# A change to a kernel

A Trainium2 kernel in raw Bass. Each change is traced through the code before it is run; then its result is given, and at the end why.

## The inputs

From the reference program:

~~~python
D_MODEL = 1024
BATCH = 1
SEQ = 512
DEPTH = 2
N_A_LAYERS = DEPTH // 2
N_B_LAYERS = DEPTH - N_A_LAYERS
HEAD_DIM = 64
SB_HEADS = D_MODEL // HEAD_DIM
NSA_HEADS = D_MODEL // HEAD_DIM
NSA_KV_GROUPS = 4
NSA_HPG = NSA_HEADS // NSA_KV_GROUPS
CMP_LEN = 32
CMP_STRIDE = 16
CMP_HIDDEN = 256
SEL_LEN = 64
SEL_TOPK = 16
WINDOW = 512
D_FF = 4 * D_MODEL
ROPE_THETA = 500000.0
ROT_DIM = HEAD_DIM // 4
Q_BLOCK = 128
NORM_EPS = 1e-5
NEG = -1e30
FORCED_SCORE = 1e6
DEPTH_2 = 1
MIX_WIDTH = D_MODEL
SWA_Q_HEADS = 8
SWA_KV_HEADS = 2
SWA_GROUP = SWA_Q_HEADS // SWA_KV_HEADS
WINDOW_2 = 128
BLOCK = 128
DIFF_HEADS = 4
DIFF_VDIM = 2 * HEAD_DIM
SWA_Q_COLS = SWA_Q_HEADS * HEAD_DIM
SWA_KV_COLS = SWA_KV_HEADS * HEAD_DIM
DIFF_QK_COLS = DIFF_HEADS * 2 * HEAD_DIM
DIFF_V_COLS = DIFF_HEADS * DIFF_VDIM
IN_COLS = SWA_Q_COLS + 2 * SWA_KV_COLS + 2 * DIFF_QK_COLS + DIFF_V_COLS
SWA_OUT = SWA_Q_HEADS * HEAD_DIM
DIFF_OUT = DIFF_HEADS * DIFF_VDIM
MEM_LEN = 256
CROSS_HEADS = 4
def setup_inputs(seed=0):
    out = dict(first_inputs(seed))
    for name, value in second_inputs(seed + 1).items():
        if name != "x":
            out[name + "_2"] = value
    return out
def setup_inputs(seed=0):
    import zlib
    import numpy as np
    out = dict(_drawn_inputs(seed))
    spreads = {}
    factors = {'kv_norm': 8.0,
     'nsa_gate_b': 4.53,
     'g_mix_2': 4.641,
     'sinks_2': 8.0,
     'lambda_q1_2': 6.379,
     'lambda_k1_2': 4.569,
     'lambda_k2_2': 4.039,
     'g_diff_2': 5.433,
     'g_cross_2': 8.0,
     'g_mem_2': 8.0,
     'g_mlp_2': 10.011,
     'g_final_2': 8.33}
    for name, (base, spread) in spreads.items():
        noise = np.random.default_rng([zlib.crc32(name.encode()), seed]).standard_normal(out[name].shape)
        drawn = base * np.exp(spread * noise) if base else spread * noise
        out[name] = __import__('jax').numpy.asarray(drawn.astype(out[name].dtype))
    for name, factor in factors.items():
        out[name] = (out[name] * factor).astype(out[name].dtype)
    return out
~~~

## The kernel

This version passes the check below. Parts that the changes do not touch are left out, as marked.

~~~python
import concourse.bass as bass
from concourse import mybir
from concourse.alu_op_type import AluOpType as ALU
from contextlib import ExitStack
import numpy as np
F32 = mybir.dt.float32
F32R = mybir.dt.float32r
I32 = mybir.dt.int32
ACT = mybir.ActivationFunctionType
AXL = mybir.AxisListType
P = 128
S = 512
D = 1024
KT = D // P
QT = S // P
MEM = 256
HD = 64
BLK = 256
CH = 4
NCMP = 31
NCP = 32
EPS = 1e-5
NEG = -1e30
BIG = 3e38
# ... lines 25 to 40 left out
QOFF = {3: 0, 2: 512, 0: 896, 1: 1024}
KOFF = {0: 0, 1: 512, 3: 896, 2: 1024}
CW = 1280
def build_program(nc, dram, out, upto=None):
    b = FIRST
    last_block = NBLK if upto is None else upto
    with ExitStack() as ctx:
        base = [(nc.sbuf_base + 63) // 64 * 64]
        def place(name, shape, dt=F32, at=None):
            size = 4 * int(np.prod(shape[1:]))
            size = (size + 31) // 32 * 32
            if at is None:
                at = base[0]
                base[0] += size
            return nc.alloc_sbuf_tensor_at(name, shape, dt, offset=at)
        def sem(name):
            return ctx.enter_context(nc.semaphore(name))
        KB = 1024
        x = place("x_res", [P, KT, S])
        HOFF = base[0]
# ... lines 61 to 67 left out
        AOFF = base[0]
        base[0] += 48 * KB
        NOFF = base[0]
        nrm = place("nrm", [P, 2, S])
        rstd = place("rstd", [P, S])
        XOFF = base[0]
        v_slc = place("v_slc", [P, QT, 256])
        v_win = place("v_win", [P, QT, 256])
# ... lines 76 to 88 stand in the diff
        sinT = place("sinT", [P, S])
        gain = place("gain", [P, len(GAINS), KT])
        gate_b = place("gate_b", [P, 48])
        sinks = place("sinks", [P, 8])
        nsink = place("nsink", [P, 8])
        cpos = place("cpos", [P, 2, 16])
        w2c = place("w2c", [P, 2, 2, HD])
        anyv = place("anyv", [P, 4])
# ... lines 97 to 100 left out
        stat_max, stat_nm, stat_sum, stat_rc, stat_fac, stat_sink = (small[:, :, k, :] for k in range(6))
# ... lines 102 to 120 left out
        q_rot = place("q_rot", [P, KT, S], at=AOFF + 16 * KB)
        probs = place("probs", [P, 2, CW], at=HOFF)
        probsT = place("probsT", [P, 2, CW], at=HOFF + 10 * KB)
        nq_rot = place("nq_rot", [P, 2, S], at=HOFF + 20 * KB)
        nq_plain = place("nq_plain", [P, 2, S], at=HOFF + 24 * KB)
        nk_slc = place("nk_slc", [P, S], at=HOFF + 28 * KB)
        nk_win = place("nk_win", [P, S], at=HOFF + 30 * KB)
        nv_slc = place("nv_slc", [P, QT, HD], at=NOFF)
# ... lines 129 to 136 stand in the diff
        va = place("va", [P, QT, P], at=AOFF + 26 * KB)
        vd = place("vd", [P, QT, 512], at=AOFF + 28 * KB)
        ka_dup = place("ka_dup", [P, 2, S], at=AOFF + 36 * KB)
        od = place("od", [P, 4, S], at=AOFF + 40 * KB)
        aq_s = place("aq_s", [P, 2, S], at=HOFF + 20 * KB)
        ak_s = place("ak_s", [P, S], at=HOFF + 24 * KB)
        av_s = place("av_s", [P, QT, HD], at=NOFF)
        dq_s = place("dq_s", [P, S], at=HOFF + 26 * KB)
# ... lines 145 to 153 left out
        ps = ctx.enter_context(nc.psum_tensor("ps", [P, 8, S], F32))
        flat = ps[:, :, :].rearrange("p a b -> p (a b)")
        sc = flat[:, 0:3 * S]
        pt = flat[:, 3 * S:6 * S]
# ... lines 158 to 162 left out
        out_stored, shifted, dup_k, dup_a = sem("out_stored"), sem("shifted"), sem("dup_k"), sem("dup_a")
        sq_ready, sq_used, std_ready, rstd_ready = sem("sq_ready"), sem("sq_used"), sem("std_ready"), sem("rstd_ready")
        y_ready, hhi_ready, h_ready, xn_ready = sem("y_ready"), sem("hhi_ready"), sem("h_ready"), sem("xn_ready")
        relu_ready, hid_y, hid_hi, hid_ready = sem("relu_ready"), sem("hid_y"), sem("hid_hi"), sem("hid_ready")
        (b_qk, b_v, z_done, zs_ready, nabs_ready, e_ready, l_ready, sp_ready, cum_done, arg_ready, a_ready, bpv_done,
         bhi_done, blo_done) = (sem("b_" + n) for n in ("qk", "v", "z", "zs", "nabs", "e", "l", "sp", "cum", "arg", "a",
                                                       "pv", "hi", "lo"))
        (st_qk, st_v, s_done, mx_ready, nm_ready, p_ready, esink_ready, den_ready, rc_ready, fac_ready, pn_ready, t_done,
         pt_copied, pv_done, ohi_done, olo_done) = (sem("s_" + n) for n in (
             "qk", "v", "s", "mx", "nm", "p", "esink", "den", "rc", "fac", "pn", "t", "ptc", "pv", "ohi", "olo"))
        b_added, b_hi, b_split, half_ready, cgel, cexp, ccmp, ccmp_done = (sem("c_" + n) for n in (
            "add", "bhi", "bsplit", "half", "gel", "exp", "cmp", "done"))
        rope_mm, rope_a, rope_b, rope_ready = sem("rope_mm"), sem("rope_a"), sem("rope_b"), sem("rope_ready")
        gsum, gexp, g_ready, lam_s, lam_e, consts_ready = sem("gsum"), sem("gexp"), sem("g_ready"), sem("lam_s"), sem("lam_e"), sem("consts_ready")
        trig_v, trig_a = sem("trig_v"), sem("trig_a")
        dsq, dsum, dstd, drstd, dy, dhi, dlo = (sem("d_" + n) for n in ("sq", "sum", "std", "rstd", "y", "hi", "lo"))
        def wait(eng, s, value):
            if not isinstance(value, int) or value > 0:
# ... lines 181 to 186 stand in the diff
        for i, (name, src, n, at, mode) in enumerate([
                ("mix0", x, S, 0, "split"), ("mlp0", x, S, b["mlp0"], "split"), ("kv", x, S, b["kv"], "split"),
                ("mix1", x, S, b["q"], "split"), ("mlp1", x, S, b["mlp1"], "split"), ("final1", x, S, b["in"], "place"),
                ("mix2", x, S, b["in"], "split"), ("mem", mem, MEM, b["ckv"], "split"), ("cross", x, S, b["cq"], "split"),
                ("mlp2", x, S, b["mlp2"], "split"), ("final2", x, S, NBLK, "place")]):
            NORMS[name] = dict(i=i, s=splits, pl=places, src=src, n=n, at=at, mode=mode, g=GAINS.index(name))
            splits += mode == "split"
            places += mode == "place"
        def tensor_norm(pe, name):
            k = NORMS[name]
            wait(pe, std_ready, k["i"])
            wait(pe, tile_free, 4 + 2 * k["at"])
# ... lines 199 to 211 left out
            wait(act, tile_free, 4 + 2 * k["at"])
# ... lines 213 to 221 left out
                wait(act, tile_done, 2 * k["at"])
# ... lines 223 to 277 left out
        def tensor_block_T(pe, blk, par, r_hi, r_lo, n, ready=None, tiles=(0, 1)):
# ... lines 279 to 288 left out
        def tensor_block_N(pe, blk, par, plan):
            pe.wait_ge(split_ready, blk + 1)
            for j, parts in plan:
                pe.wait_ge(tile_free, 2 * blk + j + 1)
                for tt, c0, cn, at in parts:
                    for k in range(KT):
                        mm = three(pe, ps[:, 2 * par + j, at:at + cn], h_hi[:, k, tt * P:tt * P + P],
# ... lines 296 to 302 left out
        def tensor_linear_T(pe, first, n, r_hi, r_lo, tokens=S, ready=None):
# ... lines 304 to 309 left out
        def vector_linear(dve, first, n, evacuate):
            def step(i, u):
                next_split(dve, "vector", first, i, u)
                for j in (0, 1):
                    dve.wait_ge(tile_done, 2 * (first + 2 * i + u) + j + 1)
                    evacuate(i, u, j, 2 * ((first + u) % 2) + j).then_inc(tile_free, 1)
# ... lines 316 to 364 left out
        def vector_mlp(dve, m):
            first = b["mlp%d" % m]
            def body(c):
                for q in range(8):
# ... lines 369 to 371 left out
                    for j in (0, 1):
                        bank = ps[:, 2 * ((first + q) % 2) + j, :]
                        dve.wait_ge(tile_done, 2 * blk + j + 1)
                        if q >= 4:
                            t = 2 * (q - 4) + j
                            dve.tensor_tensor(x[:, t, :], bank, x[:, t, :], ALU.add).then_inc(tile_free, 1)
# ... lines 378 to 381 left out
                        wait(dve, hid_ready, n)
                        dve.scalar_tensor_tensor(out=hid_buf[:, 0, :], in0=bank, scalar=0.0, in1=relu_buf[:, t % 2, :],
                                                 op0=ALU.max, op1=ALU.mult).then_inc(tile_free, 1)
                        dve.wait_ge(tile_free, 2 * blk + j + 5)
                        dve.wait_ge(hid_hi, n + 1)
                        dve.tensor_tensor(o_lo[:, t, :], hid_buf[:, 0, :], f32(o_hi[:, t, :]), ALU.subtract).then_inc(hid_ready, 1)
            chunk_steps(dve, first, body)
        relu_buf = place("relu_buf", [P, 2, S], at=NOFF)
        hid_buf = place("hid_buf", [P, 1, S], at=NOFF + 4 * KB)
# ... lines 391 to 412 stand in the diff
            def z(it, u):
                n = 2 * it + u
                r = slice(HD * u, HD * u + HD)
                pe.wait_ge(b_qk, it + 1)
                wait(pe, zs_ready, n)
                for j in range(QT):
                    mm = pe.matmul(sc[:, KOFF[j]:KOFF[j] + S - P * j], sb_ks[r, P * j:P * j + P], sb_qs[r, P * j:S],
                                   start=True, stop=True)
                mm.then_inc(z_done, 1)
            def cum(it, u):
                n = 2 * it + u
                pe.wait_ge(sp_ready, n + 1)
                wait(pe, arg_ready, n)
                for j in range(QT):
                    for i in range(j, QT):
                        mm = pe.matmul(pt[:, KOFF[j] + P * (i - j):KOFF[j] + S - P * j], upper[:, :] if i == j else ones[:, :],
                                       spl[:, KOFF[i]:KOFF[i] + S - P * i], start=(i == j), stop=(i == QT - 1))
                mm.then_inc(cum_done, 1)
            def pv(it, u):
                n = 2 * it + u
                pe.wait_ge(a_ready, n + 1)
                pe.wait_ge(b_v, it + 1)
                wait(pe, blo_done, n)
                for j in range(QT):
# ... lines 437 to 443 stand in the diff
                act.wait_ge(nabs_ready, n + 1)
                act.activation(soft[:, :], soft[:, :], ACT.Exp).then_inc(e_ready, 1)
                act.wait_ge(e_ready, n + 1)
                act.activation(soft[:, :], soft[:, :], ACT.Ln, bias=1.0).then_inc(l_ready, 1)
            def weights(it, u):
                n = 2 * it + u
                act.wait_ge(arg_ready, n + 1)
                act.activation(stick[:, u, :], stick[:, u, :], ACT.Exp).then_inc(a_ready, 1)
            def high(it, u):
                n = 2 * it + u
# ... lines 454 to 465 stand in the diff
                                                   op0=ALU.mult, op1=ALU.min)
                ins.then_inc(zs_ready, 1)
                dve.wait_ge(zs_ready, n + 1)
                dve.scalar_tensor_tensor(out=soft[:, :], in0=zs[:, u, :], scalar=-1.0, in1=zs[:, u, :], op0=ALU.mult,
                                         op1=ALU.min).then_inc(nabs_ready, 1)
            def argument(it, u):
                n = 2 * it + u
                dve.wait_ge(cum_done, n + 1)
                wait(dve, bpv_done, n - 1)
                dve.tensor_tensor(stick[:, u, :], zs[:, u, :], pt[:, 0:CW], ALU.subtract).then_inc(arg_ready, 1)
            def softplus(it, u):
                n = 2 * it + u
                dve.wait_ge(l_ready, n + 1)
                wait(dve, cum_done, n)
                dve.scalar_tensor_tensor(out=spl[:, :], in0=zs[:, u, :], scalar=0.0, in1=soft[:, :], op0=ALU.max,
                                         op1=ALU.add).then_inc(sp_ready, 1)
            def low(it, u):
                n = 2 * it + u
# ... lines 484 to 502 stand in the diff
        def scores_causal(q, k):
            return [(sc[:, QOFF[t]:QOFF[t] + P * (t + 1)], q[:, P * t:P * t + P], k[:, 0:P * (t + 1)], True, True) for t in range(QT)]
        def turns_causal(par):
            return [(pt[:, KOFF[j] + P * (t - j):KOFF[j] + P * (t - j) + P], probs[:, par, QOFF[t] + P * j:QOFF[t] + P * j + P])
                    for j in range(QT) for t in range(j, QT)]
        def values_causal(o, v, par, first, last):
# ... lines 509 to 537 stand in the diff
        def swa_units():
            units = []
            for g in range(4):
                r = slice(HD * (g % 2), HD * (g % 2) + HD)
                par = g % 2
                o = ps[r, 6 + g % 2, :]
                scores, regions, turns, values = [], [], [], []
                for t in range(QT):
# ... lines 546 to 553 left out
                units.append(dict(par=par, head=g, branch=0, opens=True, closes=True, bank=6 + g % 2, rows=r, scores=scores,
                                  regions=regions, turns=turns, copy=(P, 7 * P), values=values))
            return units
        def diff_units():
            units = []
            for c in range(2):
                r = slice(HD * c, HD * c + HD)
                units.append(dict(par=c, head=0, branch=c, opens=(c == 0), closes=(c == 1), bank=6, rows=slice(0, P),
                                  scores=scores_causal(dq_s[r, :], dk_s[r, :]),
                                  regions=[(t, QOFF[t], P * (t + 1), m_causal[:, S - P * (t + 1):S]) for t in range(QT)],
                                  turns=turns_causal(c), copy=(P, CW),
                                  values=values_causal(ps[:, 6, :], lambda j: dv_s[:, j, :], c, c == 0, c == 1)))
            return units
        def cross_units():
            units = []
            for u in range(2):
                scores, values = [], []
# ... lines 571 to 574 left out
                for mt in range(2):
                    for j in range(2):
                        values.append((ps[:, 6 + mt, :], cv_s[:, j, MEM * u + P * mt:MEM * u + P * mt + P],
                                       probsT[:, u, S * j:S * j + S], j == 0, j == 1))
                units.append(dict(par=u, head=u, branch=0, opens=True, closes=True, bank=None, rows=slice(0, P), scores=scores,
                                  regions=[(t, MEM * t, MEM, None) for t in range(QT)],
                                  turns=[(pt[:, S * j + P * t:S * j + P * t + P], probs[:, u, MEM * t + P * j:MEM * t + P * j + P])
# ... lines 582 to 587 stand in the diff
                                        ("diff", 4, diff_units(), HD ** -0.5), ("cross", 2, cross_units(), MEM ** -0.5)]:
            closes = sum(u["closes"] for u in units)
            ATT[name] = dict(n0=n0, o0=o0, i0=i0, its=its, units=units, scale=scale, closes=closes)
            n0 += its * len(units)
            o0 += its * closes
            i0 += its
        def unit_no(a, it, v):
            return a["n0"] + len(a["units"]) * it + v
        def output_no(a, it, v):
            return a["o0"] + a["closes"] * it + sum(u["closes"] for u in a["units"][:v])
        def tensor_attention(pe, name):
            a = ATT[name]
            U = a["units"]
            def scores(it, v):
                if v == 0:
                    pe.wait_ge(st_qk, a["i0"] + it + 1)
                wait(pe, mx_ready, unit_no(a, it, v))
                for o, l, r, first, last in U[v]["scores"]:
                    mm = pe.matmul(o, l, r, start=first, stop=last)
                mm.then_inc(s_done, 1)
            def turn(it, v):
                pe.wait_ge(pn_ready, unit_no(a, it, v) + 1)
                wait(pe, pt_copied, unit_no(a, it, v))
                for o, i in U[v]["turns"]:
                    mm = pe.transpose(o, i, ident[:, :])
                mm.then_inc(t_done, 1)
            def values(it, v):
                pe.wait_ge(pt_copied, unit_no(a, it, v) + 1)
                if v == 0:
                    pe.wait_ge(st_v, a["i0"] + it + 1)
                if U[v]["opens"]:
                    back = 1 if name in ("nsa", "swa") else 0
                    wait(pe, olo_done, output_no(a, it, v) - back)
# ... lines 621 to 632 stand in the diff
                act.activation(probsT[0:rows, U[v]["par"], 0:width], pt[0:rows, 0:width], ACT.Copy).then_inc(pt_copied, 1)
# ... lines 634 to 639 stand in the diff
                    sk = sinks[:, bass.ds(h, 1)] if not isinstance(h, int) else sinks[:, h:h + 1]
                    for t in range(QT):
                        ins = act.activation(stat_sink[:, par, t:t + 1], stat_nm[:, par, t:t + 1], ACT.Exp, bias=sk)
                for t, at, w, mask in U[v]["regions"]:
                    ins = act.activation(probs[:, par, at:at + w], probs[:, par, at:at + w], ACT.Exp,
                                         bias=stat_nm[:, par, t:t + 1], accum_out=stat_sum[:, par, t:t + 1])
                ins.then_inc(p_ready, 1)
            def high(it, v):
                if not U[v]["closes"]:
                    return
                act.wait_ge(pv_done, unit_no(a, it, v) + 1)
                r = U[v]["rows"]
                if name == "nsa":
                    ins = act.activation(o_hi[r, 2 * it + U[v]["head"] // 2, :], ps[r, U[v]["bank"], :], ACT.Copy)
                elif name == "swa":
                    ins = act.activation(o_hi[r, 2 * it + U[v]["head"] // 2, :], ps[r, U[v]["bank"], :], ACT.Copy)
                elif name == "diff":
                    ins = act.activation(od[:, it, 0:S // 2], ps[:, 6, 0:S // 2], ACT.Copy)
                else:
# ... lines 659 to 665 stand in the diff
            def largest(it, v):
                n = unit_no(a, it, v)
# ... lines 668 to 673 stand in the diff
                        dve.tensor_scalar(probs[:, par, at:at + w], sc[:, at:at + w], a["scale"], None, ALU.mult)
                        ins = dve.tensor_reduce(stat_max[:, par, t:t + 1], sc[:, at:at + w], AXL.X, ALU.max)
                    else:
                        ins = dve.tensor_tensor_reduce(probs[:, par, at:at + w], sc[:, at:at + w], mask, a["scale"], -BIG,
                                                       ALU.add, ALU.max, stat_max[:, par, t:t + 1])
                ins.then_inc(mx_ready, 1)
                dve.wait_ge(mx_ready, n + 1)
                if name == "swa":
                    h = 4 * it + U[v]["head"]
                    sk = nsink[:, bass.ds(h, 1)] if not isinstance(h, int) else nsink[:, h:h + 1]
                    dve.tensor_scalar(stat_nm[:, par, :], stat_max[:, par, :], -1.0, sk, ALU.mult, ALU.min).then_inc(nm_ready, 1)
                else:
                    dve.tensor_scalar(stat_nm[:, par, :], stat_max[:, par, :], -a["scale"] if name == "cross" else -1.0, None,
                                      ALU.mult).then_inc(nm_ready, 1)
# ... lines 688 to 693 stand in the diff
                    dve.tensor_tensor(stat_sum[:, par, :], stat_sum[:, par, :], stat_sink[:, par, :], ALU.add).then_inc(den_ready, 1)
                    dve.wait_ge(den_ready, n - a["n0"] + 1)
                dve.reciprocal(stat_rc[:, par, :], total[:, par, :]).then_inc(rc_ready, 1)
# ... lines 697 to 720 stand in the diff
            def low(it, v):
                if not U[v]["closes"]:
                    return
                r = U[v]["rows"]
                dve.wait_ge(ohi_done, output_no(a, it, v) + 1)
                if name in ("nsa", "swa"):
                    t = 2 * it + U[v]["head"] // 2
                    ins = dve.tensor_tensor(o_lo[r, t, :], ps[r, U[v]["bank"], :], f32(o_hi[r, t, :]), ALU.subtract)
                elif name == "diff":
                    ins = dve.tensor_copy(od[:, it, S // 2:S], ps[:, 6, S // 2:S])
                else:
                    for mt in range(2):
# ... lines 733 to 757 stand in the diff
            pool_attention(pool, "nsa", [(tile_free, 4 + 2 * b["nsa_o"]), (rope_ready, 12), (g_ready, 1), (dup_k, 256), (ccmp_done, 2)],
# ... lines 759 to 765 stand in the diff
                           lambda k: [(av_s[:, :, :], va[:, :, span(HD * k, HD)])])
        def pool_diff(pool):
            pool_attention(pool, "diff", [],
                           lambda h: [(dq_s[:, :], inp[:, 4 + h, :]), (dk_s[:, :], inp[:, 8 + h, :])],
                           lambda h: [(dv_s[:, :, :], vd[:, :, span(P * h, P)])])
# ... lines 771 to 775 left out
        def tensor_rope(pe, name, src, rot, first):
# ... lines 777 to 779 left out
            def tile(i, u):
                wait(pe, rope_b, r0 + 2 * i + u)
                pe.matmul(ps[:, 4 + (r0 + u) % 2, :], rot[:, :], src(2 * i + u), start=True, stop=True).then_inc(rope_mm, 1)
# ... lines 783 to 798 left out
        TC = 4 * NCMP
        def tensor_compress(pe):
            for c in range(2):
                for half in range(2):
# ... lines 803 to 805 left out
                    for j in (0, 1):
                        pe.wait_ge(tile_free, 2 * blk + j + 1)
                        for k in range(KT):
                            w = slice(j * P, j * P + P)
                            r = slice((16 * c + 8 * half + k) * TC, (16 * c + 8 * half + k + 1) * TC)
                            mm = three(pe, ps[:, 2 * (blk % 2) + j, 0:TC], w_hi[:, blk % 2, k, w], w_lo[:, blk % 2, k, w],
                                       bh[:, r], bl[:, r], k == 0, k == KT - 1)
                        mm.then_inc(tile_done, 1)
            pe.wait_ge(cgel, 7)
            for rows in (slice(0, HD), slice(HD, P)):
                for m in range(2):
# ... lines 817 to 833 stand in the diff
                    pool.dma_start(e_cmp[0:HD, c, g, :], src).then_inc(shifted, 16)
                    pool.dma_start(e_cmp[HD:P, c, g, 0:S - 1], src[:, 1:S]).then_inc(shifted, 16)
            pool.wait_ge(shifted, 256)
            for c in range(2):
                wait(pool, b_split, c)
                for g in range(4):
                    e = e_cmp[:, c, g, 0:16 * 32].rearrange("p (n j l) -> p j n l", j=8, l=2)
                    for half in range(2):
                        n = slice(half, half + NCMP)
                        pool.tensor_tensor(b_raw[:, 8 * half:8 * half + 8, g, :], e[:, :, n, 0],
                                           cpos[:, c, 8 * half:8 * half + 8].unsqueeze(2).broadcast_to([P, 8, NCMP]),
                                           ALU.add).then_inc(b_added, 1)
# ... lines 846 to 861 left out
        cexpb = place("cexpb", [P, 4 * TC], at=HOFF + 4 * KB)
        def vector_compress(dve):
            raw = b_raw[:, :, :, :].rearrange("p a b c -> p (a b c)")
            for c in range(2):
                dve.wait_ge(b_hi, c + 1)
                dve.tensor_tensor(bl[:, 16 * TC * c:16 * TC * (c + 1)], raw, f32(bh[:, 16 * TC * c:16 * TC * (c + 1)]),
                                  ALU.subtract).then_inc(b_split, 1)
            for c in range(2):
                for half in range(2):
# ... lines 871 to 873 left out
                    for j in (0, 1):
                        dve.wait_ge(tile_done, 2 * blk + j + 1)
                        bank = ps[:, 2 * (blk % 2) + j, 0:TC]
                        if half == 0:
                            dve.tensor_copy(cpre[:, c, j, :], bank).then_inc(tile_free, 1)
                        else:
                            dve.wait_ge(tile_free, 4 + 2 * blk)
                            dve.tensor_tensor(cpre[:, c, j, :], bank, cpre[:, c, j, :], ALU.add).then_inc(tile_free, 1)
# ... lines 882 to 887 stand in the diff
            dve.wait_ge(cgel, 2)
            dve.tensor_tensor(cexpb[:, :], w, u, ALU.mult).then_inc(cgel, 1)
            dve.wait_ge(cgel, 3)
            dve.tensor_scalar(cexpb[:, :], cexpb[:, :], -2.0 * 0.7978845608028654, EXP_MOST, ALU.mult, ALU.min).then_inc(cgel, 1)
            dve.wait_ge(cexp, 1)
            dve.tensor_scalar(cexpb[:, :], cexpb[:, :], 1.0, None, ALU.add).then_inc(cgel, 1)
# ... lines 894 to 903 stand in the diff
                pe.matmul(ps[:, 5, :], ones[:, :], nrm[:, 0, :], start=True, stop=True).then_inc(dsum, 1)
        def scalar_dnorm(act):
            for h in range(4):
                act.wait_ge(olo_done, ATT["diff"]["o0"] + h + 1)
                wait(act, dhi, h)
                act.activation(nrm[:, 0, :], od[:, h, :], ACT.Square).then_inc(dsq, 1)
                act.wait_ge(dsum, h + 1)
                wait(act, dy, h)
                act.activation(rstd[:, :], ps[:, 5, :], ACT.Sqrt, bias=eps_c[:, 0:1], scale=1.0 / P).then_inc(dstd, 1)
                act.wait_ge(dy, h + 1)
                act.activation(o_hi[:, 4 + h, :], nrm[:, 1, :], ACT.Copy).then_inc(dhi, 1)
        def vector_dnorm(dve):
            for h in range(4):
                dve.wait_ge(dstd, h + 1)
                dve.reciprocal(rstd[:, :], rstd[:, :]).then_inc(drstd, 1)
# ... lines 919 to 993 left out
        def _(sp):
# ... lines 995 to 1007 left out
        def _(pool):
# ... lines 1009 to 1032 left out
        def _(pe):
# ... lines 1034 to 1052 left out
            tensor_block_N(pe, b["gate"], b["gate"] % 2, GATES)
# ... lines 1054 to 1057 left out
            tensor_attention(pe, "nsa")
# ... lines 1059 to 1073 left out
            tensor_attention(pe, "swa")
# ... lines 1075 to 1085 left out
            pe.wait_ge(olo_done, ATT["cross"]["o0"] + 4)
# ... lines 1087 to 1091 left out
        def _(act):
            act.dma_start(x[:, :, :], dram["xT"]).then_inc(x_landed, 16)
            for name, t in CONSTS:
                act.dma_start(full(t), dram[name]).then_inc(const_landed, 16)
            scalar_consts(act)
# ... lines 1097 to 1102 stand in the diff
            scalar_mlp(act, 0)
            if stop("kv"):
                return
            scalar_norm(act, "kv")
            scalar_linear(act, b["kv"], 6)
# ... lines 1108 to 1137 left out
        def _(dve):
# ... lines 1139 to 1264 left out
    rows = lambda a: np.ascontiguousarray(np.broadcast_to(a, (P,) + a.shape))
# ... lines 1266 to 1271 left out
        w2c=np.ascontiguousarray(i["cmp_w2"].reshape(2, 2, P, HD).transpose(2, 0, 1, 3)),
# ... lines 1273 to 1286 left out
~~~

## The check

Each version is built for the chip and then run in the instruction-level simulator with its race detector on. The run must end, and the outputs must be finite and agree with the reference within bounds. A version can fail by a data race, a semaphore race, a deadlock, NaN or inf, wrong values, a read of memory that it has not written, or a refusal by the build. The simulator fills memory that was never written with NaN and refuses most reads of bytes that still belong to an earlier tile. The race detector takes semaphore waits and drains, with what follows from them, as order. Queue order serves between TensorE's matmuls and transposes, except in the row-tile case below; on another engine it does not order a compute instruction's write after an earlier compute instruction's read, whatever the distance. It also counts as data races, when nothing orders them, two engines on one PSUM bank and 32-partition quadrant, reads included; two matmuls from different row tiles of one tiling mode into one bank and quadrant; and two Pool instructions in which different Q7 cores both read or both write the same 16 partitions, the cores being counted from each operand's start partition. A wait on an engine's compute instruction covers its earlier compute instructions. Most reads of SBUF or PSUM bytes last written under another tensor's name are refused, padding included.

## Change 1, to the kernel above

~~~diff
--- before.py
+++ after.py
@@ -76,13 +76,14 @@
         k_cmp = place("k_cmp", [P, 4, NCP])
         v_cmp = place("v_cmp", [P, 4, HD])
         gates = place("gates", [P, QT, 48])
-        m_sb = place("m_sb", [P, S])
+        pcmp = place("pcmp", [P, S])
+        m_sb = place("m_sb", [P, S], at=XOFF)
         m_causal = place("m_causal", [P, S])
         m_swa = place("m_swa", [P, 2 * P])
         m_cmp = place("m_cmp", [P, QT, NCP])
         ident = place("ident", [P, P])
         ones = place("ones", [P, P])
-        upper = place("upper", [P, P])
+        upper = place("upper", [P, P], at=XOFF + 4 * KB)
         rot1 = place("rot1", [P, P])
         rot2 = place("rot2", [P, P])
         cosT = place("cosT", [P, S])
@@ -129,8 +130,11 @@
         nv_win = place("nv_win", [P, QT, HD], at=NOFF + KB)
         nk_cmp = place("nk_cmp", [P, NCP], at=NOFF + 2 * KB)
         nv_cmp = place("nv_cmp", [P, HD], at=NOFF + 2 * KB + 256)
+        cstat = place("cstat", [P, 4, 16], at=NOFF + 2 * KB + 512)
+        cmpT = place("cmpT", [P, S], at=NOFF + 3 * KB)
         cpre = place("cpre", [P, 2, 2, 4 * NCMP], at=HOFF)
         cwork = place("cwork", [P, 2, 2, 4 * NCMP], at=HOFF + 2 * KB)
+        cval = place("cval", [P, 2, 4, 4, NCP], at=HOFF + 6 * KB)
         rope_t = place("rope_t", [P, 2, S], at=NOFF)
         rope_i = place("rope_i", [P, S], I32, at=NOFF)
         inp = place("inp", [P, 13, S], at=AOFF)
@@ -181,6 +185,7 @@
                 eng.wait_ge(s, value)
         def f32(ap):
             return ap.bitcast(F32)
+        print("left", nc.sbuf_usable_end - base[0])
         NORMS = {}
         splits = 0
         places = 0
@@ -391,22 +396,22 @@
         eps_c = place("eps_c", [P, 1])
         assert base[0] <= nc.sbuf_usable_end, (base[0], nc.sbuf_usable_end)
         def pipelined(eng, iterations, units, parts):
-            for v in range(units):
+            most = max(lag for lag, _ in parts)
+            ahead = min(iterations, -(-most // units))
+            def step(it, v):
                 for lag, part in parts:
-                    if v >= lag:
-                        part(0, v - lag)
-            if iterations > 1:
-                with eng.Fori(1, iterations) as it:
+                    back, unit = divmod(v - lag, units)
+                    if not isinstance(it, int) or 0 <= it + back < iterations:
+                        part(it + back, unit)
+            for it in range(ahead):
+                for v in range(units):
+                    step(it, v)
+            if ahead < iterations:
+                with eng.Fori(ahead, iterations) as it:
                     for v in range(units):
-                        for lag, part in parts:
-                            if v >= lag:
-                                part(it, v - lag)
-                            else:
-                                part(it - 1, v - lag + units)
-            for v in range(units, units + max(lag for lag, _ in parts)):
-                for lag, part in parts:
-                    if v - lag < units:
-                        part(iterations - 1, v - lag)
+                        step(it, v)
+            for v in range(most):
+                step(iterations + v // units, v % units)
         SBH = 16
         def tensor_sb(pe):
             pe.wait_ge(tile_free, 4 + 2 * b["sb_o"])
@@ -437,7 +442,7 @@
                     mm = pe.matmul(ps[HD * u:HD * u + HD, 6 + u, P * j:S], sb_vs[:, j, HD * u:HD * u + HD],
                                    stick[:, u, KOFF[j]:KOFF[j] + S - P * j], start=(j == 0), stop=(j == QT - 1))
                 mm.then_inc(bpv_done, 1)
-            pipelined(pe, SBH // 2, 2, [(0, z), (1, cum), (2, pv)])
+            pipelined(pe, SBH // 2, 2, [(0, z), (3, pv), (1, cum)])
         def scalar_sb(act):
             def softplus(it, u):
                 n = 2 * it + u
@@ -454,12 +459,13 @@
                 r = slice(HD * u, HD * u + HD)
                 act.wait_ge(bpv_done, n + 1)
                 act.activation(o_hi[r, it, :], ps[r, 6 + u, :], ACT.Copy).then_inc(bhi_done, 1)
-            pipelined(act, SBH // 2, 2, [(0, softplus), (1, weights), (2, high)])
+            pipelined(act, SBH // 2, 2, [(3, high), (0, softplus), (1, weights)])
         def vector_sb(dve):
             def masked(it, u):
                 n = 2 * it + u
                 dve.wait_ge(z_done, n + 1)
                 wait(dve, sp_ready, n)
+                wait(dve, arg_ready, n - 1)
                 for j in range(QT):
                     c = slice(KOFF[j], KOFF[j] + S - P * j)
                     ins = dve.scalar_tensor_tensor(out=zs[:, u, c], in0=sc[:, c], scalar=HD ** -0.5, in1=m_sb[:, 0:S - P * j],
@@ -484,19 +490,24 @@
                 r = slice(HD * u, HD * u + HD)
                 dve.wait_ge(bhi_done, n + 1)
                 dve.tensor_tensor(o_lo[r, it, :], ps[r, 6 + u, :], f32(o_hi[r, it, :]), ALU.subtract).then_inc(blo_done, 1)
-            pipelined(dve, SBH // 2, 2, [(0, masked), (1, argument), (0, softplus), (2, low)])
+            pipelined(dve, SBH // 2, 2, [(0, masked), (3, low), (0, softplus), (1, argument)])
         def pool_sb(pool):
             pool.wait_ge(tile_free, 4 + 2 * b["sb_o"])
-            def stage(p):
+            def queries_keys(p):
                 wait(pool, z_done, 2 * p)
                 pool.tensor_copy(sb_qs[:, :], sb_qk[:, p, :])
                 pool.tensor_copy(sb_ks[:, :], sb_qk[:, 8 + p, :]).then_inc(b_qk, 1)
+            def pair_values(p):
                 wait(pool, bpv_done, 2 * p)
                 src = sb_v[:, :, bass.ds(P * p, P)] if not isinstance(p, int) else sb_v[:, :, P * p:P * p + P]
                 pool.tensor_copy(sb_vs[:, :, :], src).then_inc(b_v, 1)
-            stage(0)
-            with pool.Fori(1, SBH // 2) as p:
-                stage(p)
+            queries_keys(0)
+            queries_keys(1)
+            pair_values(0)
+            with pool.Fori(2, SBH // 2) as p:
+                queries_keys(p)
+                pair_values(p - 1)
+            pair_values(SBH // 2 - 1)
         CAUSAL_Q = [(t, QOFF[t], P * (t + 1)) for t in range(QT)]
         def heads_of(first_unit, iterations, units):
             return dict(base=first_unit, its=iterations, units=len(units), kinds=units)
@@ -509,29 +520,27 @@
             return [(o[:, P * j:S], v(j), probsT[:, par, KOFF[j]:KOFF[j] + S - P * j], first and j == 0, last and j == QT - 1)
                     for j in range(QT)]
         def nsa_units():
-            units = []
+            def compressed(hh):
+                r = slice(NCP * hh, NCP * hh + NCP)
+                return (ps[HD * (hh % 2):HD * (hh % 2) + HD, 6 + hh % 2, :], nv_cmp[r, :], cmpT[r, :], True, False)
+            units = [dict(par=0, head=0, branch=2, opens=True, closes=False, bank=6, rows=slice(0, HD),
+                          scores=[(sc[:, S * (hh % 2) + 2 * NCP * t + NCP * (hh // 2):S * (hh % 2) + 2 * NCP * t + NCP * (hh // 2) + NCP],
+                                   nq_plain[HD * (hh % 2):HD * (hh % 2) + HD, hh // 2, P * t:P * t + P],
+                                   nk_cmp[HD * (hh % 2):HD * (hh % 2) + HD, :], True, True) for t in range(QT) for hh in range(4)],
+                          turns=[(pt[:, P * t:P * t + P], pcmp[:, P * t:P * t + P]) for t in range(QT)],
+                          values=[compressed(0)])]
             for hh in range(4):
                 r = slice(HD * (hh % 2), HD * (hh % 2) + HD)
                 o = ps[r, 6 + hh % 2, :]
-                for br, (q, k, v) in enumerate([(nq_rot, nk_slc, nv_slc), (nq_rot, nk_win, nv_win), (nq_plain, None, None)]):
-                    n = 3 * hh + br
-                    par = n % 2
-                    unit = dict(par=par, head=hh, branch=br, opens=(br == 0), closes=(br == 2), bank=6 + hh % 2, rows=r)
-                    if br < 2:
-                        unit.update(
-                            scores=scores_causal(q[r, hh // 2, :], k[r, :]),
-                            regions=[(t, QOFF[t], P * (t + 1), m_causal[:, S - P * (t + 1):S]) for t in range(QT)],
-                            turns=turns_causal(par), copy=(P, CW),
-                            values=values_causal(o, lambda j, v=v: v[:, j, :], par, br == 0, False))
-                    else:
-                        unit.update(
-                            scores=[(sc[:, NCP * t:NCP * t + NCP], q[r, hh // 2, P * t:P * t + P], nk_cmp[r, :], True, True)
-                                    for t in range(QT)],
-                            regions=[(t, NCP * t, NCP, m_cmp[:, t, :]) for t in range(QT)],
-                            turns=[(pt[0:NCP, P * t:P * t + P], probs[:, par, NCP * t:NCP * t + NCP]) for t in range(QT)],
-                            copy=(NCP, S),
-                            values=[(o, nv_cmp[0:NCP, :], probsT[0:NCP, par, 0:S], False, True)])
-                    units.append(unit)
+                for br, (k, v) in enumerate([(nk_slc, nv_slc), (nk_win, nv_win)]):
+                    par = len(units) % 2
+                    first = [compressed(hh)] if br == 0 and hh > 0 else []
+                    units.append(dict(
+                        par=par, head=hh, branch=br, opens=(br == 0 and hh > 0), closes=(br == 1), bank=6 + hh % 2, rows=r,
+                        scores=scores_causal(nq_rot[r, hh // 2, :], k[r, :]),
+                        regions=[(t, QOFF[t], P * (t + 1), m_causal[:, S - P * (t + 1):S]) for t in range(QT)],
+                        turns=turns_causal(par), copy=(P, CW),
+                        values=first + values_causal(o, lambda j, v=v: v[:, j, :], par, False, br == 1)))
             return units
         SWQ = {0: 0, 1: 128, 2: 512, 3: 768}
         SWK = {0: 0, 1: 256, 2: 512, 3: 768}
@@ -582,6 +591,42 @@
                                          for j in range(2) for t in range(QT)],
                                   copy=(P, 2 * S), values=values))
             return units
+        grid = lambda ap: ap.rearrange("p (a b c) -> p a b c", a=QT, b=4)
+        rows_of = lambda ap: ap.rearrange("p (a b) -> p a b", b=NCP)
+        cmp4 = lambda ap: ap.rearrange("p (a b) -> p a b", a=QT)
+        def scalar_cmp_copy(act, a, it, n):
+            act.wait_ge(t_done, n + 1)
+            wait(act, pv_done, n - 1)
+            act.activation(cmpT[:, :], pt[:, 0:S], ACT.Copy).then_inc(pt_copied, 1)
+        def scalar_cmp_exp(act, it, n):
+            act.wait_ge(nm_ready, n + 1)
+            act.activation(pcmp[:, :], pcmp[:, :], ACT.Exp, scale=HD ** -0.5).then_inc(p_ready, 1)
+        def vector_cmp_largest(dve, it, n):
+            pc = pcmp[:, :]
+            for odd in (0, 1):
+                s = sc[:, S * odd:S * odd + 8 * NCP].rearrange("p (t h n) -> p t h n", t=QT, h=2)
+                d = pc.rearrange("p (t h o n) -> p t h o n", t=QT, h=2, o=2)[:, :, :, odd, :]
+                ins = dve.tensor_tensor(d, s, m_cmp[:, :, :].unsqueeze(2).broadcast_to([P, QT, 2, NCP]), ALU.add)
+            ins.then_inc(mx_ready, 1)
+            dve.wait_ge(mx_ready, n + 1)
+            dve.tensor_reduce(cstat[:, 0, :], rows_of(pc), AXL.X, ALU.max).then_inc(cs_max, 1)
+            dve.wait_ge(cs_max, it + 1)
+            dve.tensor_tensor(rows_of(pc), rows_of(pc), cstat[:, 0, :].unsqueeze(2).broadcast_to([P, 16, NCP]),
+                              ALU.subtract).then_inc(nm_ready, 1)
+        def vector_cmp_normal(dve, it, n):
+            pc = pcmp[:, :]
+            dve.wait_ge(p_ready, n + 1)
+            dve.tensor_reduce(cstat[:, 1, :], rows_of(pc), AXL.X, ALU.add).then_inc(cs_sum, 1)
+            g = gates[:, :, span(4 * it, 4)]
+            dve.tensor_tensor(cmp4(cstat[:, 2, :]), g, anyv[:, :].unsqueeze(2).broadcast_to([P, QT, 4]), ALU.mult).then_inc(cs_gate, 1)
+            dve.wait_ge(cs_sum, it + 1)
+            dve.reciprocal(cstat[:, 1, :], cstat[:, 1, :]).then_inc(cs_rc, 1)
+            dve.wait_ge(cs_rc, it + 1)
+            dve.wait_ge(cs_gate, it + 1)
+            dve.tensor_tensor(cstat[:, 3, :], cstat[:, 1, :], cstat[:, 2, :], ALU.mult).then_inc(cs_fac, 1)
+            dve.wait_ge(cs_fac, it + 1)
+            dve.tensor_tensor(rows_of(pc), rows_of(pc), cstat[:, 3, :].unsqueeze(2).broadcast_to([P, 16, NCP]),
+                              ALU.mult).then_inc(pn_ready, 1)
         ATT = {}
         n0 = o0 = i0 = 0
         for name, its, units, scale in [("nsa", 4, nsa_units(), HD ** -0.5), ("swa", 2, swa_units(), HD ** -0.5),
@@ -621,12 +666,15 @@
                 for o, l, r, first, last in U[v]["values"]:
                     mm = pe.matmul(o, l, r, start=first, stop=last)
                 mm.then_inc(pv_done, 1)
-            pipelined(pe, a["its"], len(U), [(0, scores), (1, turn), (2, values)])
+            pipelined(pe, a["its"], len(U), [(0, scores), (2, turn), (3, values)])
         def scalar_attention(act, name):
             a = ATT[name]
             U = a["units"]
             def copy(it, v):
                 n = unit_no(a, it, v)
+                if name == "nsa" and v == 0:
+                    scalar_cmp_copy(act, a, it, n)
+                    return
                 rows, width = U[v]["copy"]
                 act.wait_ge(t_done, n + 1)
                 wait(act, pv_done, n - 1)
@@ -634,6 +682,9 @@
             def expo(it, v):
                 n = unit_no(a, it, v)
                 par = U[v]["par"]
+                if name == "nsa" and v == 0:
+                    scalar_cmp_exp(act, it, n)
+                    return
                 act.wait_ge(nm_ready, n + 1)
                 if name == "swa":
                     h = 4 * it + U[v]["head"]
@@ -659,7 +710,7 @@
                     for mt in range(2):
                         ins = act.activation(o_hi[:, 4 * it + 2 * v + mt, :], ps[:, 6 + mt, :], ACT.Copy)
                 ins.then_inc(ohi_done, 1)
-            pipelined(act, a["its"], len(U), [(1, copy), (0, expo), (2, high)])
+            pipelined(act, a["its"], len(U), [(2, copy), (0, expo), (3, high)])
         def vector_attention(dve, name):
             a = ATT[name]
             U = a["units"]
@@ -668,6 +719,9 @@
                 par = U[v]["par"]
                 dve.wait_ge(s_done, n + 1)
                 wait(dve, t_done, n - 1)
+                if name == "nsa" and v == 0:
+                    vector_cmp_largest(dve, it, n)
+                    return
                 dve.sem_inc(begun)
                 for t, at, w, mask in U[v]["regions"]:
                     if mask is None:
@@ -688,6 +742,9 @@
             def normal(it, v):
                 n = unit_no(a, it, v)
                 par = U[v]["par"]
+                if name == "nsa" and v == 0:
+                    vector_cmp_normal(dve, it, n)
+                    return
                 dve.wait_ge(p_ready, n + 1)
                 total = stat_sum
                 if name == "swa":
@@ -697,24 +754,20 @@
                 dve.wait_ge(rc_ready, n + 1)
                 fac = stat_fac
                 if name == "nsa":
-                    order = (1, 2, 0)[U[v]["branch"]]
-                    c = 16 * order + 4 * it + U[v]["head"]
+                    c = 16 * (U[v]["branch"] + 1)
+                    c = c + 4 * it + U[v]["head"]
                     g = gates[:, :, bass.ds(c, 1)] if not isinstance(c, int) else gates[:, :, c:c + 1]
                     dve.tensor_tensor(stat_fac[:, par, :], stat_rc[:, par, :], g.rearrange("p a b -> p (a b)"), ALU.mult).then_inc(fac_ready, 1)
-                    fn = n + 1
+                    fn = 8 * it + v
                 elif name == "diff":
                     dve.tensor_scalar(stat_fac[:, par, :], stat_rc[:, par, :], neglam[:, 0:1] if v == 1 else 1.0, None,
                                       ALU.mult).then_inc(fac_ready, 1)
-                    fn = n - a["n0"] + ATT["swa"]["n0"] + 1
+                    fn = n - a["n0"] + 33
                 else:
                     fac = stat_rc
                     fn = None
                 if fn is not None:
                     dve.wait_ge(fac_ready, fn)
-                if name == "nsa" and U[v]["branch"] == 2:
-                    dve.tensor_tensor(stat_rc[:, par, :], stat_fac[:, par, :], anyv[:, :], ALU.mult).then_inc(den2, 1)
-                    dve.wait_ge(den2, 4 * it + U[v]["head"] + 1)
-                    fac = stat_rc
                 for t, at, w, mask in U[v]["regions"]:
                     ins = dve.tensor_scalar(probs[:, par, at:at + w], probs[:, par, at:at + w], fac[:, par, t:t + 1], None, ALU.mult)
                 ins.then_inc(pn_ready, 1)
@@ -733,25 +786,33 @@
                         t = 4 * it + 2 * v + mt
                         ins = dve.tensor_tensor(o_lo[:, t, :], ps[:, 6 + mt, :], f32(o_hi[:, t, :]), ALU.subtract)
                 ins.then_inc(olo_done, 1)
-            pipelined(dve, a["its"], len(U), [(0, largest), (0, normal), (2, low)])
-        den2 = sem("den2")
+            pipelined(dve, a["its"], len(U), [(0, largest), (1, normal), (3, low)])
+        cs_max, cs_sum, cs_gate, cs_rc, cs_fac = (sem("cs_" + n) for n in ("max", "sum", "gate", "rc", "fac"))
         begun = sem("begun")
         def pool_attention(pool, name, first, qk, vals):
             a = ATT[name]
             for s, value in first:
                 pool.wait_ge(s, value)
-            def stage(it):
+            def queries_keys(it):
                 wait(pool, s_done, a["n0"] + len(a["units"]) * it)
                 for d, s in qk(it):
                     ins = pool.tensor_copy(d, s)
                 ins.then_inc(st_qk, 1)
+            def turn_values(it):
                 wait(pool, pv_done, a["n0"] + len(a["units"]) * it)
                 for d, s in vals(it):
                     ins = pool.tensor_copy(d, s)
                 ins.then_inc(st_v, 1)
-            stage(0)
-            with pool.Fori(1, a["its"]) as it:
-                stage(it)
+            late = 1 if len(a["units"]) < 3 else 0
+            for it in range(1 + late):
+                queries_keys(it)
+            turn_values(0)
+            if 1 + late < a["its"]:
+                with pool.Fori(1 + late, a["its"]) as it:
+                    queries_keys(it)
+                    turn_values(it - late)
+            for it in range(a["its"] - late, a["its"]):
+                turn_values(it)
         def span(start, n):
             return bass.ds(start, n) if not isinstance(start, int) else slice(start, start + n)
         def pool_nsa(pool):
@@ -759,7 +820,7 @@
                            lambda g: [(nq_rot[:, :, :], q_rot[:, span(2 * g, 2), :]), (nq_plain[:, :, :], q_plain[:, span(2 * g, 2), :]),
                                       (nk_slc[:, :], k_slc[:, g, :]), (nk_win[:, :], k_win[:, g, :]), (nk_cmp[:, :], k_cmp[:, g, :])],
                            lambda g: [(nv_slc[:, :, :], v_slc[:, :, span(HD * g, HD)]), (nv_win[:, :, :], v_win[:, :, span(HD * g, HD)]),
-                                      (nv_cmp[0:NCP, :], v_cmp[0:NCP, g, :])])
+                                      (nv_cmp[:, :], v_cmp[:, g, :])])
         def pool_swa(pool):
             pool_attention(pool, "swa", [(tile_free, 4 + 2 * b["out"]), (rope_ready, 25), (dup_a, 64)],
                            lambda k: [(aq_s[:, :, :], inp[:, span(2 * k, 2), :]), (ak_s[:, :], ka_dup[:, k, :])],
@@ -817,17 +878,16 @@
                     pe.matmul(ps[rows, 5, 0:TC], w2c[:, 0, m, :], cwork[:, 0, m, :], start=(m == 0), stop=(m == 1))
             for g in range(4):
                 for m in range(2):
-                    mm = pe.matmul(ps[0:NCMP, 6, HD * g:HD * g + HD], cwork[:, 1, m, NCMP * g:NCMP * g + NCMP], w2c[:, 1, m, :],
-                                   start=(m == 0), stop=(m == 1))
+                    mm = pe.matmul(ps[:, 6, HD * g:HD * g + HD], cval[:, m, g, :, :].rearrange("p a b -> p (a b)"),
+                                   w2c[:, 1, m, :], start=(m == 0), stop=(m == 1))
             mm.then_inc(ccmp, 1)
         bh = o_hi[:, :, :].rearrange("p a b -> p (a b)")
         bl = o_lo[:, :, :].rearrange("p a b -> p (a b)")
         def pool_compress(pool):
             pool.wait_ge(tile_free, 4 + 2 * (b["kv"] + 2))
             pool.memset(k_cmp[:, :, :], 0.0).then_inc(half_ready, 1)
-            pool.memset(v_cmp[:, :, :], 0.0).then_inc(half_ready, 1)
             pool.memset(e_cmp[:, :, :, S - 1:S], 0.0).then_inc(half_ready, 1)
-            pool.wait_ge(half_ready, 3)
+            pool.wait_ge(half_ready, 2)
             for c in range(2):
                 for g in range(4):
                     src = kv_nat[HD * (g % 2):HD * (g % 2) + HD, 2 * c + g // 2, :]
@@ -882,6 +942,7 @@
             u = cpre[:, :, :, :].rearrange("p a b c -> p (a b c)")
             w = cwork[:, :, :, :].rearrange("p a b c -> p (a b c)")
             dve.wait_ge(tile_free, 4 + 2 * b["q"])
+            dve.memset(cval[:, :, :, :, NCMP:NCP], 0.0)
             dve.tensor_tensor(w, u, u, ALU.mult).then_inc(cgel, 1)
             dve.wait_ge(cgel, 1)
             dve.tensor_scalar(w, w, 0.044715, 1.0, ALU.mult, ALU.add).then_inc(cgel, 1)
@@ -894,10 +955,16 @@
             dve.wait_ge(cgel, 5)
             dve.reciprocal(cexpb[:, :], cexpb[:, :]).then_inc(cgel, 1)
             dve.wait_ge(cgel, 6)
-            dve.tensor_tensor(w, cexpb[:, :], u, ALU.mult).then_inc(cgel, 1)
+            half = 2 * TC
+            dve.tensor_tensor(w[:, 0:half], cexpb[:, 0:half], u[:, 0:half], ALU.mult)
+            for m in range(2):
+                four = lambda ap: ap[:, half + TC * m:half + TC * (m + 1)].rearrange(
+                    "p (g n) -> p g n", g=4).unsqueeze(2).broadcast_to([P, 4, 4, NCMP])
+                ins = dve.tensor_tensor(cval[:, m, :, :, 0:NCMP], four(cexpb[:, :]), four(u), ALU.mult)
+            ins.then_inc(cgel, 1)
             dve.wait_ge(ccmp, 1)
             dve.tensor_copy(k_cmp[:, :, 0:NCMP], ps[:, 5, 0:TC].rearrange("p (g n) -> p g n", g=4)).then_inc(ccmp_done, 1)
-            dve.tensor_copy(v_cmp[0:NCMP, :, :], ps[0:NCMP, 6, 0:4 * HD].rearrange("p (g n) -> p g n", g=4)).then_inc(ccmp_done, 1)
+            dve.tensor_copy(v_cmp[:, :, :], ps[:, 6, 0:4 * HD].rearrange("p (g n) -> p g n", g=4)).then_inc(ccmp_done, 1)
         def tensor_dnorm(pe):
             for h in range(4):
                 pe.wait_ge(dsq, h + 1)
@@ -1097,6 +1164,7 @@
             scalar_split(act, 0, 0, 0)
             scalar_norm(act, "mix0")
             scalar_linear(act, b["sb_qkv"], 12)
+            act.preload_act_table_set("natural_log_exp_and_others")
             scalar_sb(act)
             scalar_linear(act, b["sb_o"], 4)
             scalar_norm(act, "mlp0")
~~~

### Trace

**Step 1, hunks in order.**
- Placement: `pcmp` gets its own 2 KiB. `m_sb` moves to XOFF (under `v_slc`) and `upper` to XOFF+4K (under `v_win`).
- New `cstat` and `cmpT` go in the NOFF area, `cval` at HOFF+6K. A print is added.
- `pipelined` is rewritten for lags above one iteration.
- Stick-breaking: pv/high/low lag 3, orders changed, one `arg_ready` wait added, Pool staging split in two.
- `nsa_units`: 12 units become 9. One unit does the compressed branch's scores, softmax and transposes for four heads, and head 0's values, through `pcmp`, `cmpT` and banks 0, 1, 3, 6.
- Helpers `scalar_cmp_*`, `vector_cmp_*`, with five `cs_` semaphores replacing `den2`.
- Attention lags become 1, 2 and 3, `fac_ready` counts change, Pool staging gains `late`.
- Compression: values go through `cval`, four copies down the partitions. The `v_cmp` memset goes.
- A table preload is added on ScalarE.

**Step 2, space.** +2048 −2048 −512: the top of the allocation falls by 512 bytes. In NOFF, `nv_cmp` ends at 2560, `cstat` is 2560–2816 and `cmpT` 3072–5120, inside the 6 KiB of `nrm` and `rstd`. `cpre`, `cwork` and `cexpb` end below 6 KiB in HOFF; `cval` is 4 KiB, 6–10K.

**Step 3, are the moved constants overwritten before use?** `m_sb` and `upper` are read only in the stick-breaking stage. `v_slc` and `v_win` belong to the later "kv" stage. Other tensors at XOFF would be in lines left out; nothing printed writes there earlier.

**Step 4, `pipelined` by hand.** For 8 iterations, 2 units, `most`=3: `ahead`=2. At (0,0), lag 3 gives divmod(−3,2)=(−2,1), iteration −2, skipped. At (1,1) it gives (−1,0), unit n=0. The loop starts at 2, so `it + back` is at least 0. The tail gives (8,0): pv 13, cum 15; (8,1): pv 14; (9,0): pv 15. All sixteen run once. NSA gets `ahead`=1, diff 2, cross 2 with no loop.

**Step 5, stick-breaking hazards.** At step n PE runs z(n), pv(n−3), cum(n−1). Does masked(n) overwrite `zs[u]` before argument(n−2) reads it? `wait(dve, arg_ready, n - 1)` requires that argument; `sp_ready` n covers softplus. argument(n−1) rewrites `stick` of n−3 after `bpv_done` ≥ n−2, which is pv(n−3). `spl` waits `cum_done`, and `pt` waits `arg_ready`. pv(n) waits `blo_done` ≥ n, so bank 6+u has been read by both engines.

**Step 6, can those waits cycle?** pv(n−3) needs weights(n−3), issued in ACT step n−2, and low(n−4), in DVE step n−1. ACT high(n−3) needs pv(n−3) of PE step n, behind z(n), which needs masked(n−1) and Pool's `b_qk`. DVE low(n−3) needs that high, and ACT softplus(n) needs masked(n), which precedes low. Pool: `queries_keys(1)` needs `z_done` 2, with no value needed before pv(0) at step 3. In the loop p=2 needs `z_done` 4 and `bpv_done` 2; pv(1) is at step 4 behind z(4), already staged. Last: `pair_values(7)` needs 14. Every edge points backwards.

**Step 7, compression.** `half`=248 splits `w` into keys and values. The memset fills column 31 and the two products fill 0–30 of `cval`, so PE's 128-wide stationary is wholly written. `cgel` still reaches 7, and that wait covers the memset. The products have three free dimensions (4,4,31), the number that the Trainium skill's DVE state page gives for the tensor-tensor layout, reading its 3-D patterns as free ones. `v_cmp` is now written on all 128 rows, so its lost memset leaves no hole; the `half_ready` wait falls to 2 with two memsets.

**Step 8, compressed layout.** Scores for head hh land at 512·(hh%2)+64t+32·(hh//2). The view `(t h n)` per `odd` puts them at `pcmp` t, 2h+odd, n. A transposed 128-block has row 32hh+n, matching `nv_cmp[r, :]` and `cmpT[r, :]`. Row tile 0 goes only to bank 0 and row tile 64 only to bank 1, so no two score row tiles meet in a bank. `mx_ready` ≥ n separates the next scores.

Do the 32-row value matmuls meet? Heads 0 and 2 both use bank 6 rows 0–63, from row tiles 0 and 64. Unit 5 opens and waits `olo_done` ≥ 4it+1, after head 0's `ohi_done` and `pv_done`. Bank 7 and the next iteration follow likewise. The Trainium skill's TensorE page allows start partitions 0/32/64/96 and states that MATMULs complete in program order, so the following 128-row accumulation is behind the opener. The opener has start=True over all 512 columns; later ones add.

**Step 9, numerics.** `(sc+mask)−max`, then Exp scaled by HD^-0.5, is the same softmax. An all-masked row gives exp(0) and a finite sum, then `anyv` zeroes it. Gate columns: compressed 4it+hh, selected 16+, window 32+, equal to the old order.

**Step 10, buffers under the new lags.** largest(n) rewrites `probs[par]` after `t_done` ≥ n−1, turn(n−2). Parity breaks between unit 8 and unit 10, with unit 9 off `probs`; the distance only grows to 3. copy(9) rewrites `cmpT` after `pv_done` ≥ 8, units 0–7, and unit 7 is its last reader. `cstat` rows: the max row is safe through `p_ready`, the others through `cs_fac` and `t_done`. `stat_sum` for expo(n) is behind `nm_ready` n+1, which covers normal(n−2).

**Step 11, counts and liveness.** `fac_ready`: unit v of iteration `it` makes 8it+v; after 32, diff's first waits 33. `o0` is unchanged, four closes per group. PE turn(n−2) needs normal(n−2) at DVE step n−1; values(n−3) needs copy(n−3) at ACT step n−1. Diff staging: qk 0, qk 1 after two scores, values 0, then qk(2) at scores 4 and values(1) at pv 2. Cross skips the loop and ends with values(1). Unit 0 skips `begun`; no printed line waits on it.

**Step 12, new bytes in shared areas.** `cmpT` and `cstat` reuse `rope_t` bytes after the Pool gate `rope_ready` 12 and its staging. `cval` is written after `tile_free` 4+2·b["q"], when the compression linears are done. DVE waits `ccmp` before it leaves, so PE has read `cval` first.

**Step 13, weighing.** No fault was reached. The riskiest new access is `cmpT` being rewritten while head 3's matmul could still read it; `wait(act, pv_done, n - 1)` closes it by exactly one unit. What remains is XOFF's unseen users and the builder's view of the preload call. The forecast is a pass.

Verdict before the run: it passes the check (chance of passing: 79 in 100).

### Result

The version deadlocked.

~~~text
DeadlockException: Deadlock detected!
simulate(): machine quiescent with 19 timeline(s) still parked — deadlock:
  Core 0: DVE waits for an instruction of its own.
  The program has branches, so an instruction said to be still to come may never run.
  Core 0: DVE is stuck at I-9734 (TensorTensor, kernel.py:760): s_rc (Sem148) is 1 and must be >= 2. DVE I-9750 (Reciprocal, kernel.p
~~~

## Trying a fix

The message has DVE parked at I-9734, a TensorTensor at kernel.py:760, because `s_rc` is 1 and must be >= 2. The text is cut after I-9750, a Reciprocal, the increment still to come on the same engine. `s_rc` is `rc_ready`. In NSA `normal` waits for `n + 1`, but change 1 makes unit 0 return through `vector_cmp_normal`, whose reciprocal raises `cs_rc`. Unit 1 makes the first `rc_ready` increment and waits for 2. Step 11 recounted `fac_ready` but not this semaphore. Each iteration has nine units and eight increments, so unit v must wait for 8it+v. The four missing increments also shift the later stages: SWA starts at n=36 after 32 increments and needs 33, so these stages need n-3. Correcting the wait keeps each count on its own reciprocal; extra increments would be artificial. The other per-unit counts printed: `mx_ready`, `nm_ready`, `p_ready`, `pn_ready` and `pt_copied` are raised by unit 0's helpers, and `s_done`, `t_done` and `pv_done` by PE, whose path has no early return for unit 0.

~~~diff
--- before.py
+++ after.py
@@ -752,5 +752,5 @@
                     dve.wait_ge(den_ready, n - a["n0"] + 1)
                 dve.reciprocal(stat_rc[:, par, :], total[:, par, :]).then_inc(rc_ready, 1)
-                dve.wait_ge(rc_ready, n + 1)
+                dve.wait_ge(rc_ready, 8 * it + v if name == "nsa" else n - 3)
                 fac = stat_fac
                 if name == "nsa":
~~~

NSA counts run 1 to 32, SWA 33 to 40, diff 41 to 48 and cross 49 to 52, each reached by the reciprocal just before the wait. No space changes and no order is lost. The deadlock hid everything from the first ordinary NSA unit onward, so a race in the new lags or a wrong value in the compressed branch could still show. The printed buffer waits appear to cover them, which makes a pass likely. Chance of passing: 82 in 100.

The patched version passed the check.

The run confirms that the count closes the deadlock and that the later stages pass with it; the patched version was not run on a chip. The patch cures the fault and gives up no overlap and no part of the change. "extra increments would be artificial" is false: unit 0 has its own `dve.reciprocal`, so raising `rc_ready` there in place of `cs_rc`, and waiting for `n + 1`, is another place to mend.

## Why change 1 failed

A semaphore waited on by unit number needs one increment per unit; where a unit skips it, the waits must count the increments instead. The rule comes from the code and the message. Before the change all twelve NSA units took the common path of `normal`, so number and count agreed. A chip would hang too: this is an ordinary semaphore wait, and the Trainium skill's hang page names unsatisfiable semaphore waits as a cause (not run).

The trace in hindsight. Step 11 went wrong. Headed "counts and liveness", it recounts `fac_ready`, whose count the diff edits, but not `rc_ready`, whose wait stands unedited as context. The only semaphore that it names as skipped by unit 0 is `begun`. Listing every increment in `normal` after the new `return` and looking for each in `vector_cmp_normal` finds only `pn_ready` there. Step 11's claim that turn(n−2) has its `normal` in time therefore fails from n−2 = 1; the patched version makes it hold.

To carry over. When a new early return sends one unit of a numbered sequence to its own helper, list every semaphore that the skipped path increments and check that each one still waited on by unit number either gets its count there or has its waits recounted, in the later stages too.
